# A change to a kernel

A Trainium2 kernel in Tile. Each change is traced through the code before it is run; then its result is given, and at the end why.

## The inputs

From the reference program:

~~~python
D_MODEL = 2048
BATCH = 1
SEQ = 256
DEPTH = 2
HEAD_DIM = 128
MIX_WIDTH = D_MODEL
N_HEADS_DIFF = MIX_WIDTH // 2 // HEAD_DIM
DIFF_QK_DIM = HEAD_DIM // 2
N_HEADS_SWA = MIX_WIDTH // 2 // HEAD_DIM
N_KV_SWA = N_HEADS_SWA // 4
WINDOW = 128
BLOCK = 128
D_FF = 4 * D_MODEL
ROPE_THETA = 10000.0
EPS = 1e-6
N_MOD = 6
DIFF_W = N_HEADS_DIFF * HEAD_DIM
SWA_Q_W = N_HEADS_SWA * HEAD_DIM
SWA_KV_W = N_KV_SWA * HEAD_DIM
IN_WIDTH = 3 * DIFF_W + SWA_Q_W + 2 * SWA_KV_W
kernel_name = "hymba_style_diffattn_swa_encoder"
_drawn_inputs = setup_inputs
def setup_inputs(seed: int = 0) -> dict:
    key = jax.random.key(seed)
    ks = jax.random.split(key, 16)
    nrm = jax.random.normal
    x = nrm(ks[0], (BATCH, SEQ, D_MODEL), jnp.float32)
    c = nrm(ks[1], (BATCH, D_MODEL), jnp.float32)
    offsets = jax.random.randint(ks[2], (BATCH, 1), 0, SEQ, dtype=jnp.int32)
    positions = (offsets + jnp.arange(SEQ, dtype=jnp.int32)[None, :]).astype(jnp.int32)
    ada_w = nrm(ks[3], (DEPTH, D_MODEL, N_MOD * D_MODEL), jnp.float32) * (0.5 * D_MODEL ** -0.5)
    ada_b = nrm(ks[4], (DEPTH, N_MOD * D_MODEL), jnp.float32) * 0.1
    norm_mix = 1.0 + 0.05 * nrm(ks[5], (DEPTH, D_MODEL), jnp.float32)
    w_in = nrm(ks[6], (DEPTH, D_MODEL, IN_WIDTH), jnp.float32) * (D_MODEL ** -0.5)
    diff_lambda = nrm(ks[7], (DEPTH, 4, DIFF_QK_DIM), jnp.float32) * 0.1
    diff_subln = 1.0 + 0.05 * nrm(ks[8], (DEPTH, HEAD_DIM), jnp.float32)
    swa_sink = nrm(ks[9], (DEPTH, N_HEADS_SWA), jnp.float32)
    w_out = nrm(ks[10], (DEPTH, MIX_WIDTH, D_MODEL), jnp.float32) * (MIX_WIDTH ** -0.5)
    norm_mlp = 1.0 + 0.05 * nrm(ks[11], (DEPTH, D_MODEL), jnp.float32)
    w_up = nrm(ks[12], (DEPTH, D_MODEL, D_FF), jnp.float32) * (D_MODEL ** -0.5)
    w_down = nrm(ks[13], (DEPTH, D_FF, D_MODEL), jnp.float32) * (D_FF ** -0.5)
    final_norm = 1.0 + 0.05 * nrm(ks[14], (D_MODEL,), jnp.float32)
    return {"x": x, "c": c, "positions": positions, "ada_w": ada_w, "ada_b": ada_b,
            "norm_mix": norm_mix, "w_in": w_in, "diff_lambda": diff_lambda,
            "diff_subln": diff_subln, "swa_sink": swa_sink, "w_out": w_out,
            "norm_mlp": norm_mlp, "w_up": w_up, "w_down": w_down, "final_norm": final_norm}
def setup_inputs(seed=0):
    import zlib
    import numpy as np
    out = dict(_drawn_inputs(seed))
    spreads = {}
    factors = {'norm_mix': 5.131, 'diff_subln': 4.892, 'swa_sink': 8.0}
    for name, (base, spread) in spreads.items():
        noise = np.random.default_rng([zlib.crc32(name.encode()), seed]).standard_normal(out[name].shape)
        drawn = base * np.exp(spread * noise) if base else spread * noise
        out[name] = __import__('jax').numpy.asarray(drawn.astype(out[name].dtype))
    for name, factor in factors.items():
        out[name] = (out[name] * factor).astype(out[name].dtype)
    return out
~~~

## The kernel

This version passes the check below.

~~~python
import math
from collections import deque
from contextlib import ExitStack
import numpy as np
import concourse.bass as bass
import concourse.tile as tile
from concourse import mybir
from concourse._compat import with_exitstack
F32 = mybir.dt.float32
F32R = mybir.dt.float32r
BF16 = mybir.dt.bfloat16
I32 = mybir.dt.int32
AF = mybir.ActivationFunctionType
ALU = mybir.AluOpType
AX = mybir.AxisListType.X
PSUM = bass.MemoryType.PSUM
P = 128
S = 256
D = 2048
DEPTH = 2
NCH = D // P
FF = 4 * D
EPS = 1e-6
QA, KA, VA, QB, KB, VB = 0, 1024, 2048, 3072, 4096, 4352
HEADS = 8
DQK = 64
SLICES = {(0, 0): (256, 512, 512, 512, 256), (0, 3): (512,) * 4, (1, 0): (512,) * 4, (1, 3): (512,) * 4}
RAW = 1024
TAIL = 2
GIN = [2, 4, 4, 6]
GUP = [8, 8]
RAWB, WB = 6, 7
R0, R1, R2, R3 = (1.0, 1.0, 1.0), (0.55, 0.55, 0.65, 0.65), (0.75, 0.75, 0.75), (0.6, 0.6, 0.6, 0.6)
RATES = [dict(zip(("win", "qb", "wout"), R0)), R1, dict(zip(("win", "qb", "wout"), R2)), R3]
NEG = -1.0e30
_TWO_PI = 2.0 * math.pi
def _cw_parts():
    parts, rest = [], _TWO_PI
    for bits in (8, 8, 8):
        e = math.floor(math.log2(rest))
        q = 2.0 ** (e - bits + 1)
        p = math.floor(rest / q) * q
        parts.append(p)
        rest -= p
    parts.append(float(np.float32(rest)))
    return parts
def shape_constants():
    cst = np.zeros((P, 3 * P + 16), np.float32)
    i = np.arange(P)
    cst[:, :P] = np.eye(P, dtype=np.float32)
    q, k = i[:, None], i[None, :]
    cst[:, P : 2 * P] = np.where(k <= q, 0.0, NEG)
    cst[:, 2 * P : 3 * P] = np.where(k >= q, 0.0, NEG)
    inv_a = (10000.0 ** (-np.arange(0, 64, 2) / 64)).astype(np.float32)
    inv_b = (10000.0 ** (-np.arange(0, 128, 2) / 128)).astype(np.float32)
    cst[:, 3 * P + 0] = inv_a[i % 32]
    cst[:, 3 * P + 1] = inv_b[i % 64]
    cst[:, 3 * P + 2] = np.where(i % 64 < 32, -1.0, 1.0)
    cst[:, 3 * P + 3] = np.where(i < 64, -1.0, 1.0)
    return cst
@with_exitstack
def encoder_trunk(
    ctx: ExitStack,
    tc: tile.TileContext,
    x, c, positions, ada_w, ada_b, norm_mix, w_in, diff_lambda, diff_subln,
    swa_sink, w_out, norm_mlp, w_up, w_down, final_norm, consts, out,
):
    nc = tc.nc
    def pool(name, bufs=1, **kw):
        return ctx.enter_context(tc.tile_pool(name=name, bufs=bufs, **kw))
    cp = pool("cp")
    bp = pool("bp", 48)
    rawp = pool("rawp", RAWB)
    wp = pool("wp", WB)
    adp = pool("adp", 1)
    tp = pool("tp", 6)
    ep = pool("ep", 4)
    wtp = pool("wtp", 3)
    sp = pool("sp", 4)
    accp = pool("accp", 4, space=PSUM)
    msp = pool("msp", 2, space=PSUM)
    lgp = pool("lgp", 2, space=PSUM)
    uid = [0]
    def nm(s):
        uid[0] += 1
        return f"{s}_{uid[0]}"
    def tmp(shape=(P, 2, S), dt=F32):
        return tp.tile(list(shape), dt, tag="tmp", name=nm("tmp"))
    def bslot(dt=F32R):
        return bp.tile([P, 2, S], dt, tag="b", name=nm("b"))
    def acc_bank():
        return accp.tile([P, 2, S], F32, tag="acc", name=nm("acc"))
    def misc_bank():
        return msp.tile([P, 2, S], F32, tag="misc", name=nm("misc"))
    def small(n, tag):
        return sp.tile([P, n], F32, tag=tag, name=nm(tag))
    def const_tile(shape, name, dt=F32):
        return cp.tile(list(shape), dt, tag=name, name=name)
    def bc(ap):
        return ap.unsqueeze(1).broadcast_to([P, 2, S])
    NV = 2 * NCH + DEPTH
    def staged(n, dt=F32):
        return bslot(dt).rearrange("p a b -> p (a b)")[:, :n]
    cstage = staged(P)[:NV, :]
    nc.sync.dma_start(cstage[:NCH, :], c[0].rearrange("(r q) -> r q", q=P))
    ident = const_tile([P, P], "ident")
    nc.sync.dma_start(ident, consts[:, :P])
    nc.sync.dma_start(cstage[NCH : 2 * NCH, :], final_norm.rearrange("(r q) -> r q", q=P))
    nc.sync.dma_start(cstage[2 * NCH :, :], diff_subln)
    mean_d = const_tile([P, 1], "mean_d")
    nc.vector.memset(mean_d, 1.0 / D)
    mean_h = const_tile([P, 1], "mean_h")
    nc.vector.memset(mean_h, 1.0 / P)
    ones = const_tile([P, 1], "ones")
    nc.vector.memset(ones, 1.0)
    eps = const_tile([P, 1], "eps")
    nc.vector.memset(eps, EPS)
    halfpi = const_tile([P, 1], "halfpi")
    nc.vector.memset(halfpi, 0.5 * math.pi)
    pv = misc_bank()
    nc.tensor.transpose(pv[:, 0, :NV], cstage, ident[:NV, :NV])
    cvec = const_tile([P, NV], "cvec")
    nc.vector.tensor_copy(cvec, pv[:, 0, :NV])
    fin_g = cvec[:, NCH : 2 * NCH]
    c_act = const_tile([P, NCH], "c_act")
    nc.scalar.activation(c_act, cvec[:, :NCH], AF.Exp, scale=-1.0)
    nc.vector.tensor_scalar_add(c_act, c_act, 1.0)
    nc.vector.reciprocal(c_act, c_act)
    nc.vector.tensor_mul(c_act, c_act, cvec[:, :NCH])
    mod = {}
    vecs = []
    def ada_job(l, sec, nsec, c0, width):
        nt = nsec * width // P
        aw = ada_w[l].rearrange("(k p) (s c) -> p k s c", p=P, s=6)
        acc = adp.tile([P, nsec * width], F32, tag="ada", name=nm("ada"))
        per = RAW // (nsec * width)
        for k0 in range(0, NCH, per):
            raw = rawp.tile([P, per, nsec * width], F32, tag="raw", name=nm("araw"))
            for s in range(nsec):
                nc.sync.dma_start(
                    raw[:, :, s * width : (s + 1) * width],
                    aw[:, k0 : k0 + per, sec + s, c0 : c0 + width])
            for j in range(per):
                cc = c_act[:, k0 + j : k0 + j + 1]
                if k0 + j == 0:
                    nc.vector.tensor_scalar_mul(acc, raw[:, j, :], cc)
                else:
                    nc.vector.scalar_tensor_tensor(
                        acc, raw[:, j, :], cc, acc, op0=ALU.mult, op1=ALU.add)
            yield
        m = cp.tile([P, nt], F32, tag="mod", name=nm("mod"), bufs=28)
        for t0 in range(0, nt, 4):
            pm = misc_bank().rearrange("p a b -> p (a b)")
            tn = min(4, nt - t0)
            for t in range(tn):
                nc.tensor.transpose(pm[:, t * P : (t + 1) * P], acc[:, (t0 + t) * P : (t0 + t + 1) * P], ident)
            for t in range(tn):
                nc.scalar.activation(pm[:, t * P : (t + 1) * P], pm[:, t * P : (t + 1) * P], AF.Copy,
                                     accum_out=m[:, t0 + t : t0 + t + 1])
        npc = width // P
        for s in range(nsec):
            ch0 = c0 // P
            mm = m[:, s * npc : (s + 1) * npc]
            b0 = (sec + s) * NCH + ch0
            nc.vector.tensor_add(mm, mm, vecs[l][:, b0 : b0 + npc])
            if sec + s in (1, 4):
                n0 = 96 + (0 if sec + s == 1 else NCH) + ch0
                nc.vector.scalar_tensor_tensor(
                    mm, mm, 1.0, vecs[l][:, n0 : n0 + npc], op0=ALU.add, op1=ALU.mult)
            for t in range(npc):
                mod[(l, sec + s, ch0 + t)] = mm[:, t : t + 1]
    queue = deque()
    credit = [0.0]
    def feed(rate=None):
        credit[0] += rate if rate is not None else 1e9
        while queue and credit[0] >= 1.0:
            try:
                next(queue[0])
                credit[0] -= 1.0
            except StopIteration:
                queue.popleft()
        if not queue:
            credit[0] = 0.0
    def drain_to(n=0):
        while len(queue) > n:
            try:
                next(queue[0])
            except StopIteration:
                queue.popleft()
    def need(l, sec, chunk):
        while (l, sec, chunk) not in mod:
            try:
                next(queue[0])
            except StopIteration:
                queue.popleft()
        return mod[(l, sec, chunk)]
    for l in range(DEPTH):
        for sec in (0, 3):
            c0 = 0
            for width in SLICES[(l, sec)]:
                queue.append(ada_job(l, sec, 2, c0, width))
                c0 += width
            for c0 in range(0, D, 1024):
                queue.append(ada_job(l, sec + 2, 1, c0, 1024))
    feed(4.0)
    pos_i = staged(S, I32)
    nc.sync.dma_start(pos_i, positions[0].partition_broadcast(P))
    rates = const_tile([P, 4], "rates")
    nc.sync.dma_start(rates, consts[:, 3 * P : 3 * P + 4])
    xin = []
    for t in range(2):
        for hf in range(4):
            r = staged(512)
            nc.sync.dma_start(r, x[0, t * P : (t + 1) * P, hf * 512 : (hf + 1) * 512])
            xin.append(r)
    vstage = [staged(P) for l in range(DEPTH)]
    for l in range(DEPTH):
        nc.sync.dma_start(vstage[l][:96, :], ada_b[l].rearrange("(r q) -> r q", q=P))
        nc.sync.dma_start(vstage[l][96:112, :], norm_mix[l].rearrange("(r q) -> r q", q=P))
        nc.sync.dma_start(vstage[l][112:128, :], norm_mlp[l].rearrange("(r q) -> r q", q=P))
    masks = staged(2 * P)
    nc.sync.dma_start(masks, consts[:, P : 3 * P])
    lamw = staged(DEPTH * 4 * DQK)
    nc.sync.dma_start(lamw, diff_lambda.rearrange("l f d -> (l f d)").partition_broadcast(P))
    lamw = lamw.rearrange("p (l f d) -> p l f d", l=DEPTH, f=4)
    sinks = const_tile([P, DEPTH * HEADS], "sinks")
    nc.sync.dma_start(sinks, swa_sink.rearrange("l h -> (l h)").partition_broadcast(P))
    for l in range(DEPTH):
        pv = misc_bank()
        nc.tensor.transpose(pv[:, 0, :P], vstage[l], ident)
        v = const_tile([P, P], f"vecs{l}")
        nc.vector.tensor_copy(v, pv[:, 0, :P])
        vecs.append(v)
    X = []
    for i in range(NCH // 2):
        pt = misc_bank()
        for j in range(2):
            for t in range(2):
                f0 = (2 * i + j) * P
                nc.tensor.transpose(
                    pt[:, j, t * P : (t + 1) * P], xin[4 * t + f0 // 512][:, f0 % 512 : f0 % 512 + P], ident)
        xt = const_tile([P, 2, S], f"x{i}")
        nc.scalar.copy(xt, pt)
        X.append(xt)
    lam_init = [0.8 - 0.6 * math.exp(-0.3 * l) for l in range(DEPTH)]
    identb = const_tile([P, P], "identb", BF16)
    maskb = const_tile([P, 2 * P], "maskb", BF16)
    subln = const_tile([P, DEPTH], "subln")
    neglam = const_tile([P, DEPTH], "neglam")
    rot = {}
    def attention_tables():
        nc.vector.tensor_copy(identb, ident)
        nc.vector.tensor_copy(maskb, masks)
        for l in range(DEPTH):
            nc.vector.tensor_scalar_mul(
                subln[:, l : l + 1], cvec[:, 2 * NCH + l : 2 * NCH + l + 1], 1.0 - lam_init[l])
        for l in range(DEPTH):
            pr = tmp()
            sm = small(2, "lam")
            for i in range(2):
                nc.vector.tensor_mul(pr[:, i, :DQK], lamw[:, l, 2 * i, :], lamw[:, l, 2 * i + 1, :])
                nc.vector.tensor_reduce(sm[:, i : i + 1], pr[:, i, :DQK], axis=AX, op=ALU.add)
            nc.scalar.activation(sm, sm, AF.Exp)
            nc.vector.scalar_tensor_tensor(
                neglam[:, l : l + 1], sm[:, 1:2], -lam_init[l], sm[:, 0:1],
                op0=ALU.add, op1=ALU.subtract)
        posf = tmp()
        nc.vector.tensor_copy(posf[:, 0, :], pos_i)
        parts = _cw_parts()
        magic = 1.5 * 2.0 ** 23
        for which, col in (("a", 0), ("b", 1)):
            ang = tmp()
            kk = tmp()
            a, k = ang[:, 0, :], kk[:, 0, :]
            nc.vector.tensor_scalar_mul(a, posf[:, 0, :], rates[:, col : col + 1])
            nc.vector.tensor_scalar(k, a, 1.0 / _TWO_PI, magic, op0=ALU.mult, op1=ALU.add)
            nc.vector.tensor_scalar_add(k, k, -magic)
            for part in parts:
                nc.vector.scalar_tensor_tensor(a, k, -part, a, op0=ALU.mult, op1=ALU.add)
            nc.vector.tensor_scalar(a, a, math.pi * (1 - 2e-7), -math.pi * (1 - 2e-7), op0=ALU.min, op1=ALU.max)
            sin_t = const_tile([P, S], f"sin_{which}")
            cos_t = const_tile([P, S], f"cos_{which}")
            nc.scalar.activation(sin_t, a, AF.Sin)
            nc.scalar.activation(k, a, AF.Abs)
            last_sin = nc.scalar.activation(cos_t, k, AF.Sin, scale=-1.0, bias=halfpi)
            nc.vector.tensor_scalar_mul(sin_t, sin_t, rates[:, 2 + col : 3 + col])
            rot[which] = (cos_t, sin_t)
        with tc.issue_after(last_sin.ins):
            nc.scalar.preload_act_table_set("natural_log_exp_and_others")
    def split(raw, n):
        hi = wp.tile([P, n], F32R, tag="whl", name=nm("whi"))
        lo = wp.tile([P, n], F32R, tag="whl", name=nm("wlo"))
        nc.scalar.copy(hi, raw)
        nc.vector.tensor_tensor(lo, raw, hi.bitcast(F32), op=ALU.subtract)
        return hi, lo
    def mm3(o, lh, rh, first, last):
        (lhi, llo), (rhi, rlo) = lh, rh
        nc.tensor.matmul(o, lhsT=lhi, rhs=rhi, start=first, stop=False, skip_group_check=True)
        nc.tensor.matmul(o, lhsT=lhi, rhs=rlo, start=False, stop=False, skip_group_check=True)
        nc.tensor.matmul(o, lhsT=llo, rhs=rhi, start=False, stop=last, skip_group_check=True)
    def gemm(w, c0, width, rows, acts, kind, rate):
        wv = w.rearrange("(k p) n -> p k n", p=P)
        nb = width // 256
        banks = [acc_bank() for _ in range(nb)]
        per = min(max(RAW // width, 1), len(rows))
        n = len(rows)
        nf = {"f": width // P, "t": 0, "ft": 2}[kind]
        def emit(chunks):
            ops = []
            for ki, hi, lo in chunks:
                ahi, alo, aj = acts[ki]
                ops.append((ki == 0, ki == n - 1, hi, lo, (ahi[:, aj, :], alo[:, aj, :])))
            for t in range(nf):
                fs = slice(t * P, (t + 1) * P)
                for first, last, hi, lo, a2 in ops:
                    mm3(banks[t // 2][:, t % 2, :], (hi[:, fs], lo[:, fs]), a2,
                        first and t % 2 == 0, last and t % 2 == 1)
            if kind == "f":
                return
            for tt in range(2):
                ts = slice(tt * P, (tt + 1) * P)
                for hf in range(max(width // 512, 1)):
                    cs = slice(hf * 512, (hf + 1) * 512) if kind == "t" else slice(256, 512)
                    for first, last, hi, lo, a2 in ops:
                        if kind == "t":
                            o = banks[tt * (width // 512) + hf].rearrange("p a b -> p (a b)")
                            mm3(o, (a2[0][:, ts], a2[1][:, ts]), (hi[:, cs], lo[:, cs]), first, last)
                        else:
                            mm3(banks[1][:, tt, :], (a2[0][:, ts], a2[1][:, ts]),
                                (hi[:, cs], lo[:, cs]), first and tt == 0, last and tt == 1)
        held = []
        for u in range(0, n, per):
            raw = rawp.tile([P, per, width], F32, tag="raw", name=nm("raw"))
            nc.sync.dma_start(raw, wv[:, rows[u] : rows[u] + per, c0 : c0 + width])
            for j in range(per):
                held.append((u + j, *split(raw[:, j, :], width)))
            if n - TAIL < u + per < n:
                feed(rate)
                continue
            emit(held)
            held = []
            feed(rate)
        return banks
    def settle(banks, accs, last):
        res = []
        for i, b in enumerate(banks):
            if last:
                t = tmp()
                if accs is None:
                    nc.scalar.copy(t, b)
                else:
                    nc.vector.tensor_add(t, b, accs[i])
                res.append(t)
            elif accs is None:
                a = bslot(F32)
                nc.scalar.copy(a, b)
                res.append(a)
            else:
                nc.vector.tensor_add(accs[i], b, accs[i])
                res.append(accs[i])
        return res
    def hilo(src, alloc):
        hi, lo = alloc(), alloc()
        nc.scalar.copy(hi, src)
        nc.vector.tensor_tensor(lo, src, hi.bitcast(F32), op=ALU.subtract)
        return hi, lo
    def rope(xs, which):
        cos_t, sin_t = rot[which]
        sw = tmp()
        step = 32 if which == "a" else 64
        for g in range(0, P, 2 * step):
            nc.scalar.copy(sw[g : g + step], xs[g + step : g + 2 * step])
            nc.scalar.copy(sw[g + step : g + 2 * step], xs[g : g + step])
        nc.vector.tensor_mul(sw, sw, bc(sin_t))
        nc.vector.tensor_mul(xs, xs, bc(cos_t))
        nc.vector.tensor_add(xs, xs, sw)
        return hilo(xs, bslot)
    def rstd_of(ms, n):
        y, a = small(4, "ny")[:, :n], small(4, "na")[:, :n]
        nc.scalar.activation(a, ms, AF.Ln, bias=eps)
        nc.scalar.activation(y, a, AF.Exp, scale=-0.5)
        nc.vector.tensor_mul(a, y, y)
        nc.vector.scalar_tensor_tensor(a, ms, EPS, a, op0=ALU.add, op1=ALU.mult)
        nc.vector.tensor_scalar(a, a, -0.5, 1.5, op0=ALU.mult, op1=ALU.add)
        return y, a
    ssq = [None, None]
    def square_sum(i):
        if i == NCH // 2 - 1:
            ssq[0] = misc_bank()
        if i == 0:
            ssq[1] = cp.tile([P, 2, S], F32, tag="ssq", name=nm("ssq"))
            nc.scalar.activation(ssq[1], X[0], AF.Square)
            return
        sq = tmp()
        nc.scalar.activation(sq, X[i], AF.Square)
        nc.vector.tensor_add(ssq[1], ssq[1], sq)
        if i < NCH // 2 - 1:
            return
        for j in range(2):
            for t in range(2):
                nc.tensor.matmul(
                    ssq[0][:, 0, t : t + 1], lhsT=ssq[1][:, j, t * P : (t + 1) * P], rhs=mean_d,
                    start=j + t == 0, stop=j + t == 2, skip_group_check=True)
    def rstd_cols():
        y, a = rstd_of(ssq[0][:, 0, :2], 2)
        nc.vector.tensor_mul(y, y, a)
        return y
    def spread(cols, n):
        pb = misc_bank().rearrange("p a b -> p (a b)")
        for t in range(n):
            nc.tensor.matmul(pb[:, t * P : (t + 1) * P],
                             lhsT=cols[:, t : t + 1].broadcast_to([P, P]), rhs=ident,
                             start=True, stop=True)
        return pb
    def rstd_cols_of_input():
        ms = small(8, "ms")
        for t in range(2):
            for hf in range(4):
                sq = tmp((P, 512))
                nc.scalar.activation(sq, xin[4 * t + hf], AF.Square,
                                     accum_out=ms[:, 4 * t + hf : 4 * t + hf + 1])
        m = small(2, "m")
        nc.vector.tensor_reduce(m, ms.rearrange("p (t f) -> p t f", t=2), axis=AX, op=ALU.add)
        nc.vector.tensor_scalar_mul(m, m, 1.0 / D)
        y, a = rstd_of(m, 2)
        nc.vector.tensor_mul(y, y, a)
        return y
    def norm_x(cols=None):
        pb = spread(rstd_cols() if cols is None else cols, 2)
        r = cp.tile([P, S], F32, tag="rstd", name=nm("rstd"))
        nc.scalar.copy(r, pb[:, :S])
        return r
    def modulate(l, sec, i, rstd):
        t, v = tmp(), tmp()
        hi = bslot()
        lo = bslot()
        nc.vector.tensor_mul(t, X[i], bc(rstd))
        for j in range(2):
            G, sh = need(l, sec + 1, 2 * i + j), need(l, sec, 2 * i + j)
            nc.scalar.activation(hi[:, j, :], t[:, j, :], AF.Identity, scale=G, bias=sh)
            nc.scalar.activation(v[:, j, :], t[:, j, :], AF.Identity, scale=G, bias=sh)
        nc.vector.tensor_tensor(lo, v, hi.bitcast(F32), op=ALU.subtract)
        return hi, lo
    def transpose_hilo(wt, alloc_tmp):
        pt = misc_bank()
        for qb in range(2):
            for kb in range(2):
                nc.tensor.transpose(
                    pt[:, kb, qb * P : (qb + 1) * P], wt[:, qb, kb * P : (kb + 1) * P], ident)
        return hilo(pt, alloc_tmp)
    def tmpr():
        return wtp.tile([P, 2, S], F32R, tag="wT", name=nm("wT"))
    def av(o, vtiles, col, wT, first, last):
        for kb in range(2):
            vhi, vlo = vtiles[kb]
            mm3(o, (vhi[:, col : col + P], vlo[:, col : col + P]),
                (wT[0][:, kb, :], wT[1][:, kb, :]), first and kb == 0, last and kb == 1)
    def diff_pair(l, i, q, k, v):
        o = misc_bank()
        for t in range(2):
            head = 2 * i + t
            mx, s, r = small(4, "mx"), small(4, "s"), small(4, "r")
            es = []
            for m in range(2):
                ps = slice(m * DQK, (m + 1) * DQK)
                lg = lgp.tile([P, 2, S], F32, tag="lg", name=nm("lg"))
                for qb in range(2):
                    qs = slice(qb * P, (qb + 1) * P)
                    mm3(lg[:, qb, :], (q[0][ps, t, qs], q[1][ps, t, qs]),
                        (k[0][ps, t, :], k[1][ps, t, :]), qb == 0, qb == 1)
                nc.vector.tensor_reduce(mx[:, 2 * m : 2 * m + 2], lg, axis=AX, op=ALU.max)
                nc.vector.tensor_scalar_mul(mx[:, 2 * m : 2 * m + 2], mx[:, 2 * m : 2 * m + 2], -(DQK ** -0.5))
                e = ep.tile([P, 2, S], F32, tag="e", name=nm("e"))
                for qb in range(2):
                    z = 2 * m + qb
                    nc.scalar.activation(e[:, qb, :], lg[:, qb, :], AF.Exp, scale=DQK ** -0.5,
                                         bias=mx[:, z : z + 1], accum_out=s[:, z : z + 1])
                es.append(e)
            nc.vector.reciprocal(r, s)
            nc.vector.tensor_scalar_mul(r[:, 2:4], r[:, 2:4], neglam[:, l : l + 1])
            for qb in range(2):
                nc.scalar.activation(es[0][:, qb, :], es[0][:, qb, :], AF.Copy, scale=r[:, qb : qb + 1])
                nc.vector.scalar_tensor_tensor(
                    es[0][:, qb, :], es[1][:, qb, :], r[:, 2 + qb : 3 + qb], es[0][:, qb, :],
                    op0=ALU.mult, op1=ALU.add)
            wT = transpose_hilo(es[0], tmpr)
            av(o[:, t, :], v[head // 4], (head % 4) * P, wT, t == 0, t == 1)
        of, sq = tmp((P, 2 * S)), tmp((P, 2 * S))
        o = o.rearrange("p a b -> p (a b)")
        nc.scalar.copy(of, o)
        nc.scalar.activation(sq, of, AF.Square)
        pm = misc_bank()
        for t in range(4):
            nc.tensor.matmul(pm[:, 0, t : t + 1], lhsT=sq[:, t * P : (t + 1) * P], rhs=mean_h,
                             start=True, stop=True)
        y, a = rstd_of(pm[:, 0, :4], 4)
        nc.vector.tensor_mul(y, y, a)
        pb = spread(y, 4)
        nc.vector.scalar_tensor_tensor(
            of, of, subln[:, l : l + 1], pb, op0=ALU.mult, op1=ALU.mult)
        return hilo(of.rearrange("p (a b) -> p a b", a=2), bslot)
    def swa_pair(l, i, q, k, v):
        g = i // 2
        scale = P ** -0.5
        o = misc_bank()
        for t in range(2):
            head = 2 * i + t
            sink = sinks[:, l * HEADS + head : l * HEADS + head + 1]
            mx, s, es = small(2, "mx"), small(2, "s"), small(2, "es")
            lg = lgp.tile([P, 2, S], F32, tag="lg", name=nm("lg"))
            for qb in range(2):
                qs = slice(qb * P, (qb + 1) * P)
                mm3(lg[:, qb, :], (q[0][:, t, qs], q[1][:, t, qs]),
                    (k[0][:, g, :], k[1][:, g, :]), qb == 0, False)
                kb = 1 - qb
                nc.tensor.matmul(lg[:, qb, kb * P : (kb + 1) * P], lhsT=identb,
                                 rhs=maskb[:, qb * P : (qb + 1) * P],
                                 start=False, stop=qb == 1, skip_group_check=True)
            nc.vector.tensor_reduce(mx, lg, axis=AX, op=ALU.max)
            nc.vector.tensor_scalar(mx, mx, scale, sink, op0=ALU.mult, op1=ALU.max)
            nc.vector.tensor_scalar_mul(mx, mx, -1.0)
            e = ep.tile([P, 2, S], F32, tag="e", name=nm("e"))
            for qb in range(2):
                nc.scalar.activation(e[:, qb, :], lg[:, qb, :], AF.Exp, scale=scale,
                                     bias=mx[:, qb : qb + 1], accum_out=s[:, qb : qb + 1])
            nc.scalar.activation(es, mx, AF.Exp, bias=sink)
            nc.vector.tensor_add(s, s, es)
            nc.vector.reciprocal(s, s)
            for qb in range(2):
                nc.vector.tensor_scalar_mul(e[:, qb, :], e[:, qb, :], s[:, qb : qb + 1])
            wT = transpose_hilo(e, tmpr)
            av(o[:, t, :], v, g * P, wT, t == 0, t == 1)
        return hilo(o, bslot)
    def chunks_of(pairs):
        return [(hi, lo, j) for hi, lo in pairs for j in range(2)]
    def grouped_gemm(w, blocks, groups, get_act, rate, on_group=None):
        accs = [None] * len(blocks)
        k0 = 0
        for gi, gn in enumerate(groups):
            last = gi == len(groups) - 1
            if on_group is not None:
                on_group(gi)
            rows = list(range(k0, k0 + gn))
            acts = [get_act(kk) for kk in rows]
            k0 += gn
            for bi, (c0, width, kind, finish) in enumerate(blocks):
                banks = gemm(w, c0, width, rows, acts, kind, rate)
                if last:
                    finish(banks, accs[bi])
                else:
                    accs[bi] = settle(banks, accs[bi], False)
    def residual(banks, l, sec, i0, final):
        for b, bank in enumerate(banks):
            for j in range(2):
                ch = 2 * (i0 + b) + j
                nc.vector.scalar_tensor_tensor(
                    X[i0 + b][:, j, :], bank[:, j, :], need(l, sec, ch), X[i0 + b][:, j, :],
                    op0=ALU.mult, op1=ALU.add)
            if final:
              with tc.high_priority():
                  square_sum(i0 + b)
    def mixer(l, groups, sliced):
        rstd = norm_x(rstd_cols_of_input() if l == 0 else None)
        hc = {}
        def get_h(kk):
            i = kk // 2
            if i not in hc:
                hc[i] = modulate(l, 0, i, rstd)
                if l == 0 and i == 0:
                    attention_tables()
            return (*hc[i], kk % 2)
        qkv = {}
        def fin_kv(banks, accs):
            s = settle(banks, accs, True)
            qkv["kb"] = rope(s[0], "b")
            vt = hilo(s[1], bslot)
            qkv["vb"] = [(vt[0][:, tt, :], vt[1][:, tt, :]) for tt in range(2)]
        def fin_rot(name, which):
            def f(banks, accs):
                qkv[name] = [rope(t, which) for t in settle(banks, accs, True)]
                if name == "qa":
                    for i in range(4):
                        mixed.append(diff_pair(l, i, qkv["qa"][i], qkv["ka"][i], qkv["va"]))
                elif name == "qb":
                    for i in range(4):
                        mixed.append(swa_pair(l, i, qkv["qb"][i], qkv["kb"], qkv["vb"]))
            return f
        def fin_va(banks, accs):
            if accs is None:
                hl = [hilo(b, bslot) for b in banks]
            else:
                hl = [hilo(t, bslot) for t in settle(banks, accs, True)]
            fl = [tuple(t.rearrange("p a b -> p (a b)") for t in p) for p in hl]
            qkv["va"] = [[fl[tt * 2 + hf] for tt in range(2)] for hf in range(2)]
        mixed = []
        blocks = [
            (KB, 512, "ft", fin_kv),
            (KA, 1024, "f", fin_rot("ka", "a")),
            (VA, 1024, "t", fin_va),
            (QA, 1024, "f", fin_rot("qa", "a")),
        ]
        grouped_gemm(w_in[l], blocks, groups, get_h, sliced["win"])
        grouped_gemm(w_in[l], [(QB, 1024, "f", fin_rot("qb", "b"))], [NCH], get_h, sliced["qb"])
        for part in range(2):
            acts = chunks_of(mixed[4 * part : 4 * part + 4])
            rows = list(range(8 * part, 8 * part + 8))
            for nb in range(2):
                banks = gemm(w_out[l], nb * 1024, 1024, rows, acts, "f", sliced["wout"])
                residual(banks, l, 2, nb * 4, part == 1)
    def mlp(l, groups, rates):
        rstd = norm_x()
        hc = {}
        def get_h(kk):
            i = kk // 2
            if i not in hc:
                hc[i] = modulate(l, 3, i, rstd)
            return (*hc[i], kk % 2)
        u = []
        def fin_up(banks, accs):
            for bi, b in enumerate(banks):
                r = tmp()
                if accs is None:
                    nc.scalar.activation(r, b, AF.Relu)
                    nc.scalar.activation(r, r, AF.Square)
                else:
                    nc.vector.tensor_add(r, b, accs[bi])
                    f = r.rearrange("p a b -> p (a b)")
                    nc.vector.scalar_tensor_tensor(f, f, 0.0, f, op0=ALU.max, op1=ALU.mult)
                u.append(hilo(r, bslot))
        def up(ncols, c0, groups, rate):
            grouped_gemm(w_up[l], [(c0 + j, 1024, "f", fin_up) for j in range(0, ncols, 1024)],
                         groups, get_h, rate)
        def down(half, rate):
            acts = chunks_of(u[16 * half : 16 * half + 16])
            rows = list(range(32 * half, 32 * half + 32))
            for nb in range(2):
                banks = gemm(w_down[l], nb * 1024, 1024, rows, acts, "f", rate)
                residual(banks, l, 5, nb * 4, half == 1)
        for half in range(2):
            up(4096, 4096 * half, groups if half == 0 else [NCH], rates[2 * half])
            down(half, rates[2 * half + 1])
    mixer(0, GIN, RATES[0])
    mlp(0, GUP, RATES[1])
    mixer(1, [NCH], RATES[2])
    mlp(1, [NCH], RATES[3])
    rfin = rstd_cols()
    for i in range(NCH // 2):
        for j in range(2):
            ch = 2 * i + j
            if ch % 2:
                nc.vector.tensor_scalar_mul(X[i][:, j, :], X[i][:, j, :], fin_g[:, ch : ch + 1])
            else:
                nc.scalar.mul(X[i][:, j, :], X[i][:, j, :], fin_g[:, ch : ch + 1])
    for t in range(2):
        tk = slice(t * P, (t + 1) * P)
        r = rfin[:, t : t + 1]
        for b in range(4):
            po = acc_bank().rearrange("p a b -> p (a b)")
            for j in range(4):
                ch = 4 * b + j
                nc.tensor.transpose(po[:, j * P : (j + 1) * P], X[ch // 2][:, ch % 2, tk], ident)
            ot = tmp((P, 512))
            if b % 2:
                nc.scalar.activation(ot, po, AF.Copy, scale=r)
            else:
                nc.vector.tensor_scalar_mul(ot, po, r)
            nc.sync.dma_start(out[0, tk, b * 512 : (b + 1) * 512], ot)
_INS = ["x", "c", "positions", "ada_w", "ada_b", "norm_mix", "w_in", "diff_lambda",
        "diff_subln", "swa_sink", "w_out", "norm_mlp", "w_up", "w_down", "final_norm"]
def kernel(**inputs):
    import concourse.bacc as bacc
    from concourse.bass_utils import run_bass_kernel_spmd
    nc = bacc.Bacc("TRN2", target_bir_lowering=False, num_devices=1)
    arrays, args = {}, []
    for name in _INS + ["consts"]:
        a = shape_constants() if name == "consts" else np.ascontiguousarray(inputs[name])
        arrays[f"in_{name}_dram"] = a
        args.append(nc.dram_tensor(f"in_{name}_dram", a.shape, mybir.dt.from_np(a.dtype),
                                   kind="ExternalInput").ap())
    args.append(nc.dram_tensor("out_0_dram", (1, S, D), F32, kind="ExternalOutput").ap())
    with tile.TileContext(nc) as tc:
        encoder_trunk(tc, *args)
    r = run_bass_kernel_spmd(nc, [arrays], core_ids=[0])
    return r.results[0]["out_0_dram"]
~~~

## The check

Each version is built for the chip and then run in the instruction-level simulator with its race detector on. The run must end, and the outputs must be finite and agree with the reference within bounds. A version can fail by a data race, a semaphore race, a deadlock, NaN or inf, wrong values, a read of memory that it has not written, or a refusal by the build. The simulator fills memory that was never written with NaN and refuses most reads of bytes that still belong to an earlier tile. Tile gives a tile its slot at its first write; tiles of one tag take their slots in the order in which the code first writes them, while other ready work may be reordered; a deadlock over slots is found when the kernel is built.

## Change 1, to the kernel above

~~~diff
--- before.py
+++ after.py
@@ -69,7 +69,7 @@
     def pool(name, bufs=1, **kw):
         return ctx.enter_context(tc.tile_pool(name=name, bufs=bufs, **kw))
     cp = pool("cp")
-    bp = pool("bp", 48)
+    bp = pool("bp", 44)
     rawp = pool("rawp", RAWB)
     wp = pool("wp", WB)
     adp = pool("adp", 1)
@@ -373,8 +373,9 @@
             nc.scalar.copy(sw[g + step : g + 2 * step], xs[g : g + step])
         nc.vector.tensor_mul(sw, sw, bc(sin_t))
         nc.vector.tensor_mul(xs, xs, bc(cos_t))
-        nc.vector.tensor_add(xs, xs, sw)
-        return hilo(xs, bslot)
+        r = bslot(F32)
+        nc.vector.tensor_add(r, xs, sw)
+        return r
     def rstd_of(ms, n):
         y, a = small(4, "ny")[:, :n], small(4, "na")[:, :n]
         nc.scalar.activation(a, ms, AF.Ln, bias=eps)
@@ -441,20 +442,19 @@
             nc.scalar.activation(v[:, j, :], t[:, j, :], AF.Identity, scale=G, bias=sh)
         nc.vector.tensor_tensor(lo, v, hi.bitcast(F32), op=ALU.subtract)
         return hi, lo
-    def transpose_hilo(wt, alloc_tmp):
+    def transposed(wt):
         pt = misc_bank()
         for qb in range(2):
             for kb in range(2):
                 nc.tensor.transpose(
                     pt[:, kb, qb * P : (qb + 1) * P], wt[:, qb, kb * P : (kb + 1) * P], ident)
-        return hilo(pt, alloc_tmp)
-    def tmpr():
-        return wtp.tile([P, 2, S], F32R, tag="wT", name=nm("wT"))
+        wT = wtp.tile([P, 2, S], F32, tag="wT", name=nm("wT"))
+        nc.scalar.copy(wT, pt)
+        return wT
     def av(o, vtiles, col, wT, first, last):
         for kb in range(2):
-            vhi, vlo = vtiles[kb]
-            mm3(o, (vhi[:, col : col + P], vlo[:, col : col + P]),
-                (wT[0][:, kb, :], wT[1][:, kb, :]), first and kb == 0, last and kb == 1)
+            nc.tensor.matmul(o, lhsT=vtiles[kb][:, col : col + P], rhs=wT[:, kb, :],
+                             start=first and kb == 0, stop=last and kb == 1, skip_group_check=True)
     def diff_pair(l, i, q, k, v):
         o = misc_bank()
         for t in range(2):
@@ -466,8 +466,8 @@
                 lg = lgp.tile([P, 2, S], F32, tag="lg", name=nm("lg"))
                 for qb in range(2):
                     qs = slice(qb * P, (qb + 1) * P)
-                    mm3(lg[:, qb, :], (q[0][ps, t, qs], q[1][ps, t, qs]),
-                        (k[0][ps, t, :], k[1][ps, t, :]), qb == 0, qb == 1)
+                    nc.tensor.matmul(lg[:, qb, :], lhsT=q[ps, t, qs], rhs=k[ps, t, :],
+                                     start=qb == 0, stop=qb == 1, skip_group_check=True)
                 nc.vector.tensor_reduce(mx[:, 2 * m : 2 * m + 2], lg, axis=AX, op=ALU.max)
                 nc.vector.tensor_scalar_mul(mx[:, 2 * m : 2 * m + 2], mx[:, 2 * m : 2 * m + 2], -(DQK ** -0.5))
                 e = ep.tile([P, 2, S], F32, tag="e", name=nm("e"))
@@ -483,7 +483,7 @@
                 nc.vector.scalar_tensor_tensor(
                     es[0][:, qb, :], es[1][:, qb, :], r[:, 2 + qb : 3 + qb], es[0][:, qb, :],
                     op0=ALU.mult, op1=ALU.add)
-            wT = transpose_hilo(es[0], tmpr)
+            wT = transposed(es[0])
             av(o[:, t, :], v[head // 4], (head % 4) * P, wT, t == 0, t == 1)
         of, sq = tmp((P, 2 * S)), tmp((P, 2 * S))
         o = o.rearrange("p a b -> p (a b)")
@@ -510,8 +510,8 @@
             lg = lgp.tile([P, 2, S], F32, tag="lg", name=nm("lg"))
             for qb in range(2):
                 qs = slice(qb * P, (qb + 1) * P)
-                mm3(lg[:, qb, :], (q[0][:, t, qs], q[1][:, t, qs]),
-                    (k[0][:, g, :], k[1][:, g, :]), qb == 0, False)
+                nc.tensor.matmul(lg[:, qb, :], lhsT=q[:, t, qs], rhs=k[:, g, :],
+                                 start=qb == 0, stop=False, skip_group_check=True)
                 kb = 1 - qb
                 nc.tensor.matmul(lg[:, qb, kb * P : (kb + 1) * P], lhsT=identb,
                                  rhs=maskb[:, qb * P : (qb + 1) * P],
@@ -528,7 +528,7 @@
             nc.vector.reciprocal(s, s)
             for qb in range(2):
                 nc.vector.tensor_scalar_mul(e[:, qb, :], e[:, qb, :], s[:, qb : qb + 1])
-            wT = transpose_hilo(e, tmpr)
+            wT = transposed(e)
             av(o[:, t, :], v, g * P, wT, t == 0, t == 1)
         return hilo(o, bslot)
     def chunks_of(pairs):
@@ -573,8 +573,9 @@
         def fin_kv(banks, accs):
             s = settle(banks, accs, True)
             qkv["kb"] = rope(s[0], "b")
-            vt = hilo(s[1], bslot)
-            qkv["vb"] = [(vt[0][:, tt, :], vt[1][:, tt, :]) for tt in range(2)]
+            vt = bslot(F32)
+            nc.scalar.copy(vt, s[1])
+            qkv["vb"] = [vt[:, tt, :] for tt in range(2)]
         def fin_rot(name, which):
             def f(banks, accs):
                 qkv[name] = [rope(t, which) for t in settle(banks, accs, True)]
@@ -586,11 +587,14 @@
                         mixed.append(swa_pair(l, i, qkv["qb"][i], qkv["kb"], qkv["vb"]))
             return f
         def fin_va(banks, accs):
-            if accs is None:
-                hl = [hilo(b, bslot) for b in banks]
-            else:
-                hl = [hilo(t, bslot) for t in settle(banks, accs, True)]
-            fl = [tuple(t.rearrange("p a b -> p (a b)") for t in p) for p in hl]
+            fl = []
+            for i, b in enumerate(banks):
+                t = bslot(F32)
+                if accs is None:
+                    nc.scalar.copy(t, b)
+                else:
+                    nc.vector.tensor_add(t, b, accs[i])
+                fl.append(t.rearrange("p a b -> p (a b)"))
             qkv["va"] = [[fl[tt * 2 + hf] for tt in range(2)] for hf in range(2)]
         mixed = []
         blocks = [
~~~

### Trace

1. The diff, hunk by hunk.
- `bp = pool("bp", 44)`: tag "b" falls from 48 slots to 44. Each slot is [P, 2, S] of 4 bytes, 2048 bytes per partition.
- `rope`: writes the sum into a new `bslot(F32)` and returns one tile instead of a hi/lo pair.
- `transposed`: one F32 "wT" tile from `wtp` (3 slots), copied from a misc bank.
- `av`: one fp32 matmul per kb replaces `mm3`.
- `diff_pair` and `swa_pair`: logits from one fp32 matmul each into the "lg" bank, plus the two `transposed` calls.
- `fin_kv`: V becomes one F32 tile, and `vb` holds two slices of it.
- `fin_va`: four F32 tiles, copied from banks or summed with `accs[i]`.

2. `rope`: is the result written before it is read, and in full? `nc.vector.tensor_add(r, xs, sw)` covers [P, 2, S]. `sw` is filled by copies: for "a", g is 0 and 64, writing rows 0-31, 32-63, 64-95 and 96-127; for "b", g is 0, writing rows 0-63 and 64-127. Both SBUF inputs start at partition 0, and so does the output. The returned object is a tile, so `qkv["qa"][i]` and `qkv["kb"]` are now tiles. `q[ps, t, qs]` has 64 rows and 128 columns, and `k[ps, t, :]` has 64 rows and 256 columns. These indices agree with the new return value.

3. Logits in `diff_pair`: for qb=0 the matmul has start=True and clears the bits of the 2 KiB bank. For qb=1 it has start=False, stop=True on columns 256-511, whose bits are clear, so it overwrites. The Trainium skill (PSUM page) describes precisely this overwrite where the bit is clear. For m=1 the operands both start at partition 64 and have K=64. Output is fp32, 256 columns, within one bank. The values are sound.

4. Logits in `swa_pair`: qb=0 writes columns 0-255 with start=True, then the bf16 mask matmul adds on columns 128-255, where bits are set. qb=1 overwrites columns 256-511, then the mask adds on columns 256-383 (kb=0) with stop=True. `k[:, g, :]` has g = i // 2, which is 0 or 1 and within the tile's middle dim. Each matmul has operands of one kind: fp32 with fp32, bf16 with bf16. Nothing fails here.

5. `transposed` and `av`: four transposes fill all 512 columns of the misc bank and `nc.scalar.copy(wT, pt)` reads it. `wT[:, kb, :]` is [128, 256]. The first `av` matmul of t=0 has start=True, the three that follow across kb and t have start=False, and the last has stop=True. For t=1, kb=0 writes fresh columns and kb=1 adds. Each head now takes one "wT" tile of three slots, released after its two matmuls. No growth.

6. V layouts: `vtiles[kb]` for swa is `vt[:, tt, :]`, [P, 256], and col is g * 128, so 0 or 128. For diff, `fl[tt * 2 + hf]` is [P, 512] and col reaches 384, ending at 512. In `fin_va`, `t` is written at [P, 2, S] before its rearranged view is stored; both branches write it whole. PSUM appears only once as input to `tensor_add(t, b, accs[i])`. Operands are legal.

7. Slots of "b" in mixer 0: do 44 hold? Modulated activations are 8 pairs, 16 tiles, kept through the QB gemm. Accumulators are 2 + 4 + 4 + 4 = 14, so 30 before the last finishes. Afterwards the accumulators give way to kb 1, vb 1, ka 4, va 4, qa 4, again 30. The diff outputs add 4 pairs, 8 tiles: 38. After QB and its four rope tiles, the 16 activations can go and 8 more mixed tiles arrive. The smaller attention footprint fits in 44.

8. Slots of "b" in `mlp`, which no other hunk shrinks. `hc` keeps the 8 pairs of `modulate(l, 3, i, rstd)`: 16 tiles. They are read in `up(...)` of half 0 and again in half 1, because `get_h` returns the stored `hc[i]`. None can be released before the half-1 gemms.
`fin_up` appends `u.append(hilo(r, bslot))` per bank. Half 0 covers 4096 columns, four blocks of 1024, four banks each: 16 pairs, 32 tiles. At the last one, 16 + 32 = 48.

9. Can the walk through layer 0, half 0 end with fewer than 48 held? Groups are [8, 8]. After group 0: 8 activations and 16 accumulators, 24. In group 1: 16 activations and 16 accumulators, 32. Block 0 finishes: 4 accumulators go, 8 u tiles come, 36. Block 1: 40. Block 2: 44. Block 3 frees its last 4 accumulators and needs 8 more: 16 + 32 = 48, against 44. The last two pairs find no slot.

10. Could `down(0)` release early u tiles first? `acts = chunks_of(u[0:16])` is read by both `nb` gemms. The nb=0 gemm takes four banks of `accp`, which has only 4, and its accumulation runs over 32 chunks, including those of u[14] and u[15]. The nb=1 gemm needs banks freed by `residual(banks, l, 5, ...)`, which waits on that full accumulation. So u[0] is not released until nb=1 reads it, nb=1 waits on nb=0, nb=0 waits on u[14] and u[15], and those wait on a slot. Activations depend on half 1, whose gemms are queued for the same four banks after `down(0)`. The cycle closes, whichever ready work is reordered.

11. Is the old constant consistent? The passing version had 48 slots and this peak is 48, so the count matches it exactly. The saving in attention lowers a different peak.

12. Weighing: the attention hunks are sound in shapes, start flags and written bytes. The slot shortage in `mlp(0, ...)` is met on every schedule while slots are assigned at build. The forecast is a deadlock over the "b" slots.

Verdict before the run: it deadlocks (chance of passing: 3 in 100).

### Result

The version deadlocked.

~~~text
DeadlockException: Deadlock detected!
Tile b_1273_7420 (needed by I-7422, InstTensorCopy from kernel.py::364) is waiting for a slot of tag 'b' of pool 'bp' (bufs=44); all of that tag's slots are held by b_1068_6167, b_1069_6168, b_1072_6177, b_1073_6178, b_1076_6187, b_1077_6188, b_1093_6259, b_1094_6260, b_1130_6530, b_1131_6531, b_1133_6537, b_1134_6538, b_1136_6544, b_1137_6545, b_1139_6551, b_1140_6552, b_1174_6814, b_1175_6815, b_1177_6821, b_1178_6822, b_1180_6828, b_1181_6829, b_1183_6835, b_1184_6836, b_1218_7098, b_1219_7099, b_1221_7105, b_1222_7106, b_1224_7112, b_1225_7113, b_1227_7119, b_1228_7120, b_1267_7406, b_1268 [cut]
Tile wlo_1398_8419 (needed by I-8421, InstTensorTensor from kernel.py::294) is waiting for a slot of tag 'whl' of pool 'wp' (bufs=7); all of that tag's slots are held by whi_1386_8344, whi_1390_8378, whi_1393_8408, whi_1397_8418, wlo_1387_8345, wlo_1391_8379, wlo_1394_8409.
Tile raw_1421_8644 (needed by I-8645, InstDMACopy from kernel.py::334) is waiting for a slot of tag 'raw' of pool 'rawp' (bufs=6); all of that tag's slots are held by raw_1396_8416, raw_1403_8482, raw_1407_8516, raw_1410_8546, raw_1414_8580, raw_1418_8614.
If the tiles on a line above must be live at the same time, raise bufs= for their tag or give some of them another tag.
  line 685, in kernel: with tile.TileContext(nc) as tc:
~~~

## Trying a fix

Steps 8 to 10 found it: `b_1273_7420` fits the third pair of step 9's block 3, waiting on 44 held slots (list cut). The change's `bp = pool("bp", 44)` set it off; a repair that keeps these activations and `u` tiles live together under tag "b" must supply 48. The `whl` and `raw` waits look like its consequences.

~~~diff
--- before.py
+++ after.py
@@ -70,5 +70,5 @@
         return ctx.enter_context(tc.tile_pool(name=name, bufs=bufs, **kw))
     cp = pool("cp")
-    bp = pool("bp", 44)
+    bp = pool("bp", 48)
     rawp = pool("rawp", RAWB)
     wp = pool("wp", WB)
~~~

Half 0 of `mlp(0, ...)` again gets its 16 activation tiles plus 32 `u` tiles, 48 in all, and `mlp(1, ...)` peaks at the same count. Mixer peaks stay below that with single fp32 tiles for Q, K and V. Space equals the passing version's, since `wtp` keeps three slots of equal size. What remains is a fault in the fp32 attention that the build-time deadlock hid; its shapes, start flags and written bytes look sound, so that weighs little. Chance of passing: 94 in 100.

The patched version passed the check.

The run confirms that 48 slots let the version build and agree with the reference; the patched version was not run on a chip. The patch cures the fault for the check and keeps the fp32 attention, giving up only the four slots that the change took from "b". The attention hunks passed together, so no single one is proven alone.

## Why change 1 failed

The rule that decides the case is the one that the check and the message state: a tile waits while every slot of its tag is held, so a tag needs as many slots as its largest set of tiles that must be live together. Before the change the pool had 48 slots, exactly the MLP's peak, and that count alone protected the unchanged MLP lines.

On a chip. The build stops while the instructions are being ordered, so no program exists and nothing reaches a chip.

The trace in hindsight. The forecast was right. Step 9 decided it with its count against 44, and step 10 closed the cycle by showing that `down(0)` cannot release an early `u` tile. The results settle that the MLP peak, which the attention saving does not touch, breaks the pool of 44, and that the attention rewrite, run in the patched version, gives values within the bounds.

To carry over. When a change shrinks a shared pool because one phase now needs fewer slots, recount the peak of every other phase that uses the same tag, here the MLP's kept activations plus all of one half's `u` tiles.
